# A change to a kernel

A Trainium2 kernel in raw Bass. Each change is traced through the code before it is run; then its result is given, and at the end why.

## The inputs

From the reference program:

~~~python
D_MODEL = 1024
BATCH = 1
SEQ = 256
DEPTH = 2
CTX_LEN = 256
GRID_W = 64
HEAD_DIM = 64
ROPE_THETA = 10000.0
EPS = 1e-6
NEG_INF = -1e30
D_FF = 2816
N_BRANCH = 4
BRANCH_W = 256
WA_Q_HEADS = 4
WA_KV_HEADS = 2
WA_WINDOW = 128
WA_BLOCK = 128
NA_HEADS = 4
NA_ROWS = 8
NA_COLS = 16
NA_QCOLS = 16
NA_KCOLS = 32
GA_Q_HEADS = 4
GA_KV_HEADS = 2
GA_BLOCK = 128
SSM_HEADS = 4
SSM_HEAD_DIM = 64
SSM_GROUPS = 2
SSM_STATE = 128
SSM_CONV = 5
SSM_CHUNK = 128
SSM_INNER = SSM_HEADS * SSM_HEAD_DIM
SSM_CONV_CH = SSM_INNER + 2 * SSM_GROUPS * SSM_STATE
IN_SIZES = (WA_Q_HEADS * HEAD_DIM, WA_KV_HEADS * HEAD_DIM, WA_KV_HEADS * HEAD_DIM,
            NA_HEADS * HEAD_DIM, NA_HEADS * HEAD_DIM, NA_HEADS * HEAD_DIM,
            GA_Q_HEADS * HEAD_DIM, GA_KV_HEADS * HEAD_DIM, GA_KV_HEADS * HEAD_DIM,
            SSM_INNER, SSM_CONV_CH, 2 * SSM_HEADS,
            N_BRANCH * D_MODEL)
kernel_name = 'hybrid_flow_backbone'
~~~

The reference program's inputs, by name, type and shape:

~~~text
x: float32 [1, 256, 1024]
c: float32 [1, 1024]
ctx: float32 [1, 256, 1024]
c_ctx: float32 [1024]
w_mod: float32 [2, 1024, 9216]
b_mod: float32 [2, 9216]
norm_ffn1: float32 [2, 1024]
ffn1_w_gate: float32 [2, 1024, 2816]
ffn1_w_up: float32 [2, 1024, 2816]
ffn1_w_down: float32 [2, 2816, 1024]
norm_mix: float32 [2, 1024]
w_in: float32 [2, 1024, 6920]
b_gate: float32 [2, 4096]
attn_sink: float32 [2, 4]
na_rpb: float32 [2, 4, 15, 31]
qk_norm_q: float32 [2, 64]
qk_norm_k: float32 [2, 64]
ssm_conv_w: float32 [2, 5, 768]
ssm_conv_b: float32 [2, 768]
ssm_dt_bias: float32 [2, 2, 4]
ssm_a_log: float32 [2, 2, 4]
ssm_d: float32 [2, 4]
ssm_norm: float32 [2, 256]
w_branch: float32 [2, 4, 256, 1024]
w_out: float32 [2, 1024, 1024]
norm_ffn2: float32 [2, 1024]
ffn2_w_gate: float32 [2, 1024, 2816]
ffn2_w_up: float32 [2, 1024, 2816]
ffn2_w_down: float32 [2, 2816, 1024]
final_norm: float32 [1024]
~~~

## The kernel

This version passes the check below. Parts that the changes do not touch are left out, as marked.

~~~python
from contextlib import ExitStack
import numpy as np
import concourse.bass as bass
from concourse import mybir
F32 = mybir.dt.float32
F32R = mybir.dt.float32r
ALU = mybir.AluOpType
ACT = mybir.ActivationFunctionType
AX_X = mybir.AxisListType.X
P = 128
LAYERS = 2
D = 1024
DC = D // P
LAT, CTX = 256, 256
TOK = LAT + CTX
FF = 2816
HD = 64
# ... lines 18 to 45 left out
CONST_COLS = {}
# ... lines 47 to 54 left out
def constants():
    c = np.zeros((P, CONSTS), np.float32)
    def put(name, a):
        lo, hi = CONST_COLS[name]
        c[:a.shape[0], lo:hi] = a
# ... lines 60 to 84 left out
    pos = np.arange(LAT)
    axes = np.stack([pos // GRID_W, pos % GRID_W], 0).astype(np.float32)
# ... lines 87 to 97 left out
class Signal:
    def __init__(self, nc, ctx, name, values, by=1):
        self.sem = ctx.enter_context(nc.semaphore(name))
        self.name, self.values, self.by, self.count = name, values, by, 0
    def done(self, ins, step=None):
# ... lines 103 to 107 left out
    def wait(self, eng, step):
        eng.wait_ge(self.sem, self.values.get((self.name, step), self.by))
class Unit:
    def __init__(self, kind, rows, dmas):
        self.kind, self.rows, self.dmas = kind, rows, dmas
SLOTS = 4
SLOT_ROWS = 10
PARTS = [(0, 8), (8, 8), (16, 6)]
# ... lines 116 to 119 left out
PORTIONS = {(0, "in"): (0, 2 * DC, (0,), ()), (0, "gate"): (2 * DC, 3 * DC, (), (0,)), (0, "rest"): (3 * DC, 9 * DC, (1, 2), (1, 2)),
            (1, "in"): (0, 3 * DC, (0,), (0,)), (1, "rest"): (3 * DC, 9 * DC, (1, 2), (1, 2))}
def plan_units():
    units, first = [], {}
    def stage(name, n, kind, rows, dmas=1):
        first[name] = len(units)
        units.extend(Unit(kind, rows, dmas) for _ in range(n))
    for l in range(LAYERS):
        if l == 0:
            stage("mod", MOD_FIRST, "mod", DC)
        for ffn in (1, 2):
            if ffn == 2:
                stage(("in", l), IN_CHUNKS, "product", DC)
                stage(("merge", l), 4 * DC, "product", DC + 2, 2)
                stage(("out", l), DC, "product", DC)
            for part, (_, n) in enumerate(PARTS):
                first["up", l, ffn, part] = len(units)
                for _ in range(2 * n):
                    if (l, ffn, part) in MOD_AT:
                        units.extend(Unit("mod", DC, 1) for _ in range(MOD_AT[l, ffn, part][2]))
                    units.append(Unit("product", DC, 1))
                stage(("down", l, ffn, part), DC, "product", n)
    count, products = [0] * SLOTS, 0
    for u, unit in enumerate(units):
        unit.slot = u % SLOTS
        count[unit.slot] += 16 * unit.dmas
        unit.loaded = count[unit.slot]
        unit.product = products
        products += unit.kind == "product"
    return units, first
def build(nc, values, x, c, ctx_tokens, c_ctx, w_mod, b_mod, norm_ffn1, ffn1_w_gate, ffn1_w_up, ffn1_w_down,
# ... lines 151 to 154 left out
    product_units = [u for u, unit in enumerate(units) if unit.kind == "product"]
    ffn_weights = {1: (ffn1_w_gate, ffn1_w_up, ffn1_w_down), 2: (ffn2_w_gate, ffn2_w_up, ffn2_w_down)}
    with ExitStack() as ctx:
        def sb(name, shape, dt=F32, where=ctx):
            return where.enter_context(nc.sbuf_tensor(name, shape, dt))
        def signal(name, by=1):
            return Signal(nc, ctx, name, values, by)
# ... lines 162 to 165 left out
        w_hi = [sb(f"w_hi{s}", [P, SLOT_ROWS, P], F32R) for s in range(2)]
        w_lo = [sb(f"w_lo{s}", [P, SLOT_ROWS, P], F32R) for s in range(2)]
# ... lines 168 to 192 left out
        tokf = sb("tokf", [P, 4, 8])
        tokb = sb("tokb", [P, 4, 8])
        nct = sb("nct", [P, 4, 8])
        tct = sb("tct", [P, 2, 8])
        tot = sb("tot", [P, 8])
        wdt_raw = sb("wdt_raw", [P, DC, 8])
        wdt_hi = sb("wdt_hi", [P, DC, 8], F32R)
        wdt_lo = sb("wdt_lo", [P, DC, 8], F32R)
        with ExitStack() as region:
            inner_hi = sb("inner_hi", [P, 8, TOK], F32R, region)
            inner_lo = sb("inner_lo", [P, 8, TOK], F32R, region)
        with ExitStack() as region:
            Q = sb("Q", [P, 8, TOK], F32, region)
            with ExitStack() as mixer:
                K = sb("K", [P, 14, TOK], F32, mixer)
                v_tok = sb("v_tok", [P, 4, 4 * P], F32, mixer)
                x_tok = sb("x_tok", [P, 4, 2 * P], F32, mixer)
                k_swap = sb("k_swap", [P, 2, TOK], F32, mixer)
            with ExitStack() as merge:
                y_hi = sb("y_hi", [P, 8, TOK], F32R, merge)
                y_lo = sb("y_lo", [P, 8, TOK], F32R, merge)
        with ExitStack() as region:
            x_in = sb("x_in", [P, 4, D], F32, region)
            pack1 = sb("pack1", [P, LAYERS, P], F32, region)
            cond_in = sb("cond_in", [2 * DC, P], F32, region)
            pack2 = sb("pack2", [PACK2, LAYERS, P], F32, region)
            out_rows = sb("out_rows", [P, 2, D], F32, region)
        bias_rows = nc.dram_tensor("bias_rows", (LAYERS, 4, 2 * ROWS - 1, GRID_W, P), F32, kind="Internal").ap()
        mod_rows = nc.dram_tensor("mod_rows", (LAYERS, 2, 4, MOD_CHUNKS * P), F32, kind="Internal").ap()
        bank = [ctx.enter_context(nc.psum_tensor(f"bank{b}", [P, TOK], F32)) for b in range(8)]
        def const(name):
            lo, hi = CONST_COLS[name]
            return cst[:, lo:hi]
        def chunk(c):
            return Q[:, QCHUNKS.index(c)] if c in QCHUNKS else K[:, KCHUNKS.index(c)]
        loaded = [ctx.enter_context(nc.semaphore(f"loaded{s}")) for s in range(SLOTS)]
# ... lines 229 to 234 stand in the diff
        inner_lo_made = ctx.enter_context(nc.semaphore("inner_lo_made"))
        added = ctx.enter_context(nc.semaphore("added"))
        gate_done = ctx.enter_context(nc.semaphore("gate_done"))
        gated = ctx.enter_context(nc.semaphore("gated"))
        branch_added = ctx.enter_context(nc.semaphore("branch_added"))
        mod_copied = ctx.enter_context(nc.semaphore("mod_copied"))
        mod_stored = ctx.enter_context(nc.semaphore("mod_stored"))
        mod_loads = signal("mod_loads", 16)
        mod_turned = signal("mod_turned")
        start_loads = signal("start_loads", 16)
        const_loads = signal("const_loads", 16)
        cond_loads = signal("cond_loads", 16)
        pack_loads = signal("pack_loads", 16)
        layer_loads = signal("layer_loads", 16)
        bias_loads = signal("bias_loads", 16)
        rows_written = signal("rows_written", 16)
        out_stored = signal("out_stored", 16)
        pe_start = signal("pe_start")
        start_copied = signal("start_copied")
        cond_ready = signal("cond_ready")
        vectors = signal("vectors")
        squares = signal("squares")
        sums = signal("sums")
        roots = signal("roots")
        normed = signal("normed")
        h_hi_made = signal("h_hi_made")
        h_made = signal("h_made")
        act_chain = signal("act_chain")
        dve_chain = signal("dve_chain")
        pool_chain = signal("pool_chain")
        projected = signal("projected")
        prep_done = signal("prep_done")
        prep_read = signal("prep_read")
        prepared = signal("prepared")
        act_read = signal("act_read")
        act_prepared = signal("act_prepared")
# ... lines 271 to 278 left out
        y_stored = signal("y_stored")
# ... lines 280 to 288 left out
        y_made = signal("y_made")
# ... lines 290 to 307 left out
        def first_part(last_layer, t):
            per = 1 if last_layer else 2
            return t // per if t % per == 0 else None
        def second_part(last_layer, t):
            per = 1 if last_layer else 2
            return t // per if t % per == per - 1 else None
# ... lines 314 to 330 left out
        block = ctx.enter_context(nc.Block())
        def tokens(l, name):
            return LAT if l == LAYERS - 1 and name in ("q", "merge", "ffn2") else TOK
        def in_tokens(l, c):
            return tokens(l, "q") if c in QCHUNKS or c >= SC_ else TOK
# ... lines 336 to 339 left out
        for l in range(LAYERS):
            for ffn in (1, 2):
                for part, (_, n) in enumerate(PARTS):
# ... lines 343 to 370 left out
        def _(sp):
            def columns(w, l, col, rows=None, row0=0):
                v = w[l].rearrange("(c p) n -> p c n", p=P)
                if rows is not None:
                    v = v[:, row0:row0 + rows, :]
                return v[:, :, bass.ds(col, P)]
            def load(u, i, per, *sources):
                unit = units[u]
                if u >= SLOTS or not isinstance(i, int):
                    old = units[u - SLOTS + per[0]]
                    if old.kind == "mod":
                        sp.wait_ge(unit_done, u - SLOTS + 1 + i * per[0])
                    else:
                        sp.wait_ge(lo_made, old.product - per[1] + 1 + i * per[1])
                for rows, src in sources:
                    sp.dma_start(raw[unit.slot][:, rows[0]:rows[1], :], src).then_inc(loaded[unit.slot], 16)
# ... lines 387 to 398 left out
            for l in range(LAYERS):
                if l == 0:
                    stage(first["mod"], MOD_FIRST, lambda j: [((0, DC), columns(w_mod, 0, j * P))])
                for ffn in (1, 2):
                    wg, wu, wd = ffn_weights[ffn]
                    if ffn == 2:
                        for pos, col in enumerate(IN_ORDER):
                            load(first["in", l] + pos, 0, (0, 0), ((0, DC), columns(w_in, l, col * P)))
                        u0 = first["merge", l]
                        def merge_unit(k, d, i):
                            load(u0 + k, i, (SLOTS, SLOTS) if not isinstance(i, int) else (0, 0),
                                 ((0, DC), columns(w_in, l, GATE_COL + k * D + d * P)),
                                 ((DC, DC + 2), w_branch[l, k].rearrange("(c p) n -> p c n", p=P)[:, :, bass.ds(d * P, P)]))
                        for k in range(4):
                            merge_unit(k, 0, 0)
                        with sp.Fori(1, DC) as d:
                            for k in range(4):
                                merge_unit(k, d, d)
                        stage(first["out", l], DC, lambda j: [((0, DC), columns(w_out, l, j * P))])
                    for part, (c0, n) in enumerate(PARTS):
                        u0 = first["up", l, ffn, part]
                        extra = MOD_AT.get((l, ffn, part))
                        ahead = extra[2] if extra else 0
                        step = 1 + ahead
                        def turn_loads(i, per):
                            for j in range(4):
                                for q in range(ahead):
                                    load(u0 + step * j + q, i, per, ((0, DC), columns(
                                        w_mod, extra[0], i * (4 * ahead * P) + (extra[1] + ahead * j + q) * P)))
                                load(u0 + step * j + step - 1, i, per,
                                     ((0, DC), columns((wg, wu)[j % 2], l, i * (2 * P) + (c0 + j // 2) * P)))
                        turn_loads(0, (0, 0))
                        with sp.Fori(1, n // 2) as i:
                            turn_loads(i, (4 * step, 4))
                        stage(first["down", l, ffn, part], DC, lambda j: [((0, n), columns(wd, l, j * P, n, c0))])
            for t in range(2):
                start_copied.wait(sp, ("out", t))
                out_stored.done(sp.dma_start(out[0, t * P:(t + 1) * P, :], out_rows[:, t, :]), t)
            out_stored.wait(sp, 1)
        def split_hi(act, n, i=0, per=(0, 0)):
            if n >= len(product_units):
                return
# ... lines 441 to 453 stand in the diff
            body(0)
            if n_turns > 2:
                with eng.Fori(1, n_turns - 1) as i:
                    body(i)
            if n_turns > 1:
                body(n_turns - 1)
        def at(u0, j, i, step=1):
            j = step * j + step - 1
            return (u0 + 4 * step * i + j, 0, (0, 0)) if isinstance(i, int) else (u0 + j, i, (4 * step, 4))
        def step_of(l, ffn, part):
            return 1 + MOD_AT[l, ffn, part][2] if (l, ffn, part) in MOD_AT else 1
        mod_first = {"start": 0}
        n_mod = MOD_FIRST // 4
        for key in sorted(MOD_AT):
            mod_first[key] = n_mod
            n_mod += PARTS[key[2]][1] // 2 * MOD_AT[key][2]
        mod_first["end"] = n_mod
        portion_fours = {(0, "in"): MOD_FIRST // 4, (0, "gate"): mod_first[0, 1, 1], (0, "rest"): mod_first[0, 2, 0],
# ... lines 472 to 490 stand in the diff
                for step in range(DC + 2):
                    for which, ((u, _, _), k) in enumerate(((a, step), (b, step - 2))):
                        if not 0 <= k < DC:
                            continue
                        if which == 0:
                            h_made.wait(pe, (*key, k))
# ... lines 497 to 503 stand in the diff
                            if which == 0 and between:
                                between()
            def h_rhs(n):
                return lambda k: (h_hi[:, k, 0:n], h_lo[:, k, 0:n])
            def sum_square(key, n, k):
                squares.wait(pe, (key, k))
                mm = pe.matmul(bank[6][:, 0:n], const("ones"), wa[:, k % 2, 0:n], start=(k == 0), stop=(k == DC - 1))
                sums.done(mm, (key, k))
            def modulation(u, i, per, j, m):
                unit = units[u]
                pe.wait_ge(loaded[unit.slot], unit.loaded + i * (16 * per[0] // SLOTS))
                if j == 0 and m is not None:
                    pe.wait_ge(mod_copied, m)
                for k in range(DC):
                    rows = slice(32 * (k % 4), 32 * (k % 4) + 32)
                    mm = pe.matmul(bank[7][rows, j * P:(j + 1) * P], cact[:, k, :], raw[unit.slot][:, k, :],
                                   start=(k < 4), stop=(k >= 4))
                mm.then_inc(unit_done, 1)
            def turn_modulation(l, portion):
                mod_loads.wait(pe, (l, portion))
                r0, r1, _, _ = PORTIONS[l, portion]
                n = r1 - r0
                pe.wait_ge(mod_copied, portion_fours[l, portion])
                for s in range(2):
                    for j in range(4):
                        mm = pe.matmul(bank[7][:, s * MOD_CHUNKS + r0:s * MOD_CHUNKS + r1], scores_flat[0:n, (4 * s + j) * P:(4 * s + j + 1) * P],
                                       const("ident")[0:n, 0:n], start=(j == 0), stop=(j == 3))
                mod_turned.done(mm, (l, portion))
            def up(l, ffn, part, n):
                u0, c0 = first["up", l, ffn, part], inner_first[l, ffn, part]
                step = step_of(l, ffn, part)
                if (ffn, part) == (1, 0):
                    vectors.wait(pe, (l, "in"))
                if (l, ffn, part) == (0, 1, 1):
                    vectors.wait(pe, (0, "gate"))
                def body(i):
                    start = 0
                    if part == 0 and isinstance(i, int) and i == 0:
                        m0 = mod_first.get((l, ffn, part))
                        if step == 2:
                            modulation(u0, 0, (0, 0), 0, m0)
                        for j in range(2):
                            pe.wait_ge(silu_done if j == 0 else inner_made, c0)
                        first_pair(at(u0, 0, 0, step), at(u0, 1, 0, step), n, (l, ffn),
                                   (lambda: modulation(u0 + 2, 0, (0, 0), 1, m0)) if step == 2 else None)
                        start = 2
                    for j in range(start, 4):
                        u, ii, per = at(u0, j, i, step)
                        for q in range(step - 1):
                            index = (step - 1) * j + q
                            modulation(u - (step - 1) + q, ii, per, index % 4, i * (step - 1) + (mod_first[l, ffn, part] + index // 4))
# ... lines 555 to 561 stand in the diff
                if key and d > 0:
                    sum_square(key, n, d - 1)
                for args in next_modulation(l, name, d):
                    turn_modulation(*args)
                if key and d == DC - 1:
                    sum_square(key, n, d)
            def down(l, ffn, part, n):
                u0, a0 = first["down", l, ffn, part], add_first[l, (ffn, part)]
                rows = PARTS[part][1]
                last = inner_first[l, ffn, part] + rows
# ... lines 572 to 579 stand in the diff
                    n = in_tokens(l, NORMED[i])
                    if i > 0:
                        act_read.wait(pe, (l, "qk", i - 1))
                    squares.wait(pe, (l, "qk", i))
                    mm = pe.matmul(bank[5][:, 0:n], const("blockones"), wa[:, i % 2, 0:n], start=True, stop=True)
                elif step == "rope":
                    c = ROTATED[i]
                    if i >= 2:
                        prep_read.wait(pe, (l, "rope", i - 2))
                    if c in NORMED:
                        prepared.wait(pe, (l, "qk", NORMED.index(c)))
                    else:
                        projected.wait(pe, (l, c))
                    mm = pe.matmul(bank[6 + i % 2][:, 0:LAT], const("rot"), chunk(c)[:, 0:LAT], start=True, stop=True)
                elif step == "swap":
                    c = SWAPPED[i]
                    prepared.wait(pe, (l, "rope", ROTATED.index(c)))
                    if c == CK:
                        act_read.wait(pe, (l, "qk", 2))
                    else:
                        prep_read.wait(pe, (l, "v", 3))
                    mm = pe.matmul(bank[5][:, :], const("swap"), chunk(c), start=True, stop=True)
                elif step == "v":
                    if i == 0:
                        act_prepared.wait(pe, (l, "swap", 1))
                    else:
                        prep_read.wait(pe, (l, "v", i - 1))
                    projected.wait(pe, (l, VCHUNKS[i]))
                    for t in range(4):
                        mm = pe.transpose(bank[5][:, t * P:(t + 1) * P], chunk(VCHUNKS[i])[:, t * P:(t + 1) * P], const("ident"))
                elif step == "dt":
                    prepared.wait(pe, (l, "wdt"))
                    for k in range(DC):
                        pe.matmul(bank[4][0:8, :], wdt_hi[:, k, :], h_hi[:, k, :], start=(k == 0), stop=False)
                        pe.matmul(bank[4][0:8, :], wdt_hi[:, k, :], h_lo[:, k, :], start=False, stop=False)
                        mm = pe.matmul(bank[4][0:8, :], wdt_lo[:, k, :], h_hi[:, k, :], start=False, stop=(k == DC - 1))
                elif step == "x":
# ... lines 617 to 651 left out
                start_loads.wait(pe, "all")
                for l in range(LAYERS):
                    pe.transpose(bank[0][:, l * P:(l + 1) * P], pack1[:, l, :], const("ident"))
                for l in range(LAYERS):
                    mm = pe.transpose(bank[0][:, 256 + l * PACK2:256 + (l + 1) * PACK2], pack2[:, l, :], const("ident")[0:PACK2, 0:PACK2])
                pe_start.done(mm, "packs")
            for l in range(LAYERS):
                last_layer = l == LAYERS - 1
                if l == 0:
                    cond_ready.wait(pe, "c")
                    cleared.wait(pe, "all")
                    for i in range(MOD_FIRST // 4):
                        for j in range(4):
                            modulation(*at(first["mod"], j, i), j, i or None)
                        if i == 1:
                            turn_packs()
                        for k in start_chunks(i):
                            if k == 0:
                                pack_loads.wait(pe, "all")
                            if k >= 3:
                                start_copied.wait(pe, ("x", k - 3))
                            for t in range(4):
                                mm = pe.transpose(bank[1 + k % 3][:, t * P:(t + 1) * P], x_in[:, t, k * P:(k + 1) * P], const("ident"))
                            pe_start.done(mm, ("x", k))
                            if k > 0:
                                sum_square((0, 1), TOK, k - 1)
                    sum_square((0, 1), TOK, DC - 1)
                    turn_modulation(0, "in")
                for part in range(len(PARTS)):
                    up(l, 1, part, TOK)
                    down(l, 1, part, TOK)
                u0 = first["in", l]
                for pos, c in enumerate(IN_ORDER):
                    if pos >= 4:
                        projected.wait(pe, (l, IN_ORDER[pos - 4]))
                    if pos == 0:
                        const_loads.wait(pe, "all")
# ... lines 689 to 695 stand in the diff
                n_tasks = len(tasks)
                n = tokens(l, "q")
                def mix(job):
                    br, h, st, _ = tasks[2 * job]
                    if job >= 1:
                        y_stored.wait(pe, (l, job - 1))
                    turned_copied.wait(pe, (l, 2 * job + 1))
                    row = HD * (h % 2)
                    v0 = value_column(br, h)
                    tiles = range(4) if st == 0 else range(2, 4)
                    for t in tiles:
                        mm = pe.matmul(bank[4][row:row + HD, 0:LAT], v_tok[:, t, v0:v0 + HD], turned_probs[job % 2][:, t, :],
                                       start=(t == tiles[0]), stop=(t == tiles[-1]))
                    mixed.done(mm, (l, job))
                def spread_sums(h, r):
                    if h > 0 or r > 0:
                        spread.wait(pe, (l, h - 1 + r, 1 - r))
                    mm = pe.matmul(bank[6][:, :], const("sel")[0:8, (4 * r + h) * P:(4 * r + h + 1) * P], dt_t[:, :],
                                   start=True, stop=True)
                    cum_spread.done(mm, (l, h, r))
                for t in range(n_tasks + 5):
                    head = spread_head(first_part(last_layer, t))
                    if t == 0:
                        projected.wait(pe, (l, IN_ORDER[-1]))
                        act_prepared.wait(pe, (l, "swap", 0))
                        prepared.wait(pe, (l, "cumtok", 0))
                    if head is not None:
                        spread_sums(head, 0)
                    if t < n_tasks:
                        br, h, st, qt = tasks[t]
                        if t >= 2:
                            exped.wait(pe, (l, t - 2))
                        row = HD * (h % 2)
                        q = chunk((AQ, BQ, CQ)[br] + h // 2)[row:row + HD, st * LAT + qt * P:st * LAT + (qt + 1) * P]
                        if br == 1:
                            k = chunk(BK + h // 2)
                        elif h // 2 == h % 2:
# ... lines 733 to 738 left out
                    if 2 <= t < n_tasks + 2:
# ... lines 740 to 745 left out
                        turned.done(mm, (l, s))
                    if t % 2 == 0 and 0 <= (t - 4) // 2 < n_tasks // 2:
                        mix((t - 4) // 2)
                    slot = second_part(last_layer, t)
                    head = spread_head(slot)
                    if head is not None:
                        spread_sums(head, 1)
                    found = source_step(behind(slot, 1))
                    if found:
                        step, h, s = found
                        nn = n if s >= 2 else LAT
                        if step > 0:
                            weighed.wait(pe, (l, step - 1))
                        g = h // 2
                        mm = pe.matmul(bank[5][:, 0:nn], chunk(SB_ + g)[:, s * P:(s + 1) * P], chunk(SC_ + g)[:, 0:nn], start=True, stop=True)
                        cb_done.done(mm, (l, step))
                    found = source_step(behind(slot, 2))
                    if found:
                        step, h, s = found
                        nn = n if s >= 2 else LAT
                        if step == 8:
                            ssm_read.wait(pe, (l, "y", 0))
                        weighed.wait(pe, (l, step))
                        row = HD * (h % 2)
                        mm = pe.matmul(bank[7][row:row + HD, 0:nn], x_tok[:, s, h * HD:(h + 1) * HD], weighed_by[step % 2][:, 0:nn],
                                       start=(step % 4 == 0), stop=(step % 4 == 3))
                        ssm_done.done(mm, (l, step))
                for g in range(2):
                    squares.wait(pe, (l, "ssm", g))
                    mm = pe.matmul(bank[6][:, 0:n], const("ones"), wa[:, g, 0:n], start=(g == 0), stop=(g == 1))
                prep_done.done(mm, (l, "ssm"))
                u0 = first["merge", l]
                g0 = l * 4 * DC
                turned_copied.wait(pe, (l, n_tasks - 1))
                def merge_turn(d):
                    straight = isinstance(d, int)
                    for k in range(4):
# ... lines 783 to 805 stand in the diff
                    up(l, 2, part, n)
                    down(l, 2, part, n)
            for t in range(2):
                for half in range(2):
                    for k in range(4 * half, 4 * half + 4):
                        if t == 0:
                            normed.wait(pe, ("final", k))
                        mm = pe.transpose(bank[2 * t + half][:, (k % 4) * P:(k % 4 + 1) * P], X[:, k, t * P:(t + 1) * P], const("ident"))
                    pe_start.done(mm, ("out", t, half))
        @block.scalar
        def _(act):
            def square(key, n, k):
                if k >= 2:
                    sums.wait(act, (key, k - 2))
                squares.done(act.activation(wa[:, k % 2, 0:n], X[:, k, 0:n], ACT.Square), (key, k))
            def root(key, psum_signal, step, psum, dst, scale):
                psum_signal.wait(act, step)
                roots.done(act.activation(dst, psum, ACT.Sqrt, bias=eps_col[0:psum.shape[0], 0:1], scale=scale), key)
            def norm_block(l, which, n, mod_i):
                root((l, which), sums, ((l, which), DC - 1), bank[6][:, 0:n], rstd[:, 0:n], 1.0 / D)
                vectors.wait(act, (l, "in" if mod_i == 0 else "rest"))
                for k in range(DC):
                    normed.wait(act, (l, which, k))
                    for st in streams(n):
                        cols = slice(st * LAT, (st + 1) * LAT)
                        ins = act.activation(h_hi[:, k, cols], wa[:, k % 2, cols], ACT.Identity,
                                             bias=mod[:, 3 * mod_i * DC + k, st:st + 1])
                    h_hi_made.done(ins, (l, which, k))
            def up(l, ffn, part, n):
                u0, c0 = first["up", l, ffn, part], inner_first[l, ffn, part]
                n0 = units[u0].product
                step = step_of(l, ffn, part)
                def body(i):
                    straight = isinstance(i, int)
                    for j in range(4):
                        _, ii, per = at(u0, j, i, step)
                        c = c0 + j // 2
# ... lines 843 to 845 left out
                        split_hi(act, n0 + j + 2 + (4 * i if straight else 0), ii, per)
                        if j % 2 == 0:
                            act.wait_ge(unit_done, u0 + step * (j + 1) + i * (4 * step))
                            if not (straight and c + 2 * i < 2):
                                act.wait_ge(inner_made, i * 2 + (c - 1))
                            act.activation(wa[:, (j // 2) % 2, 0:n], bank[j][:, 0:n], ACT.Silu).then_inc(silu_done, 1)
                        if j % 2 == 1:
                            act.wait_ge(inner_made, i * 2 + (c + 1))
                            act.activation(inner_hi[:, bass.ds(i * 2 + j // 2, 1), 0:n], wb[:, (j // 2) % 2:(j // 2) % 2 + 1, 0:n],
                                           ACT.Copy).then_inc(inner_hi_made, 1)
                turns(act, PARTS[part][1] // 2, body)
            def copy_modulation(done, m):
                act.wait_ge(unit_done, done)
# ... lines 859 to 861 left out
            def block_splits(l, name, u0):
                key, n = next_norm(l, name)
                for d in range(DC):
                    if key and d == 0:
                        act.activation(early_root[:, n_roots[key]:n_roots[key] + 1], eps_col[:, 0:1], ACT.Sqrt)
                    split_hi(act, units[u0].product + d + 2)
# ... lines 868 to 870 left out
            def prepare(l, step, i):
                if step == "square":
                    c = NORMED[i]
                    n = in_tokens(l, c)
# ... lines 875 to 878 left out
                elif step == "qk":
                    n = in_tokens(l, NORMED[i])
# ... lines 881 to 887 left out
                elif step == "conv" and i > 0 or step == "convend":
                    j = i if step == "convend" else i - 1
                    m = in_tokens(l, XS + j)
# ... lines 891 to 925 left out
            for l in range(LAYERS):
# ... lines 927 to 951 left out
                for pos, c in enumerate(IN_ORDER):
                    n = in_tokens(l, c)
                    split_hi(act, units[u0 + pos].product + 2)
                    act.wait_ge(unit_done, u0 + pos + 1)
                    src = bank[pos % 4][:, 0:n]
# ... lines 957 to 966 left out
                    for step, i in PREP.get(pos, ()):
# ... lines 968 to 970 left out
                n_tasks = len(tasks)
                def store_y(job):
                    br, h, st, _ = tasks[2 * job]
                    row = HD * (h % 2)
                    mixed.wait(act, (l, job))
                    y_stored.done(act.activation(chunk((AQ, BQ, CQ)[br] + h // 2)[row:row + HD, st * LAT:(st + 1) * LAT],
# ... lines 977 to 982 left out
                for t in range(n_tasks + 5):
# ... lines 984 to 997 left out
                    if t < n_tasks:
# ... lines 999 to 1008 left out
                    if 2 <= t < n_tasks + 2:
                        s = t - 2
                        _, _, st, qt = tasks[s]
# ... lines 1012 to 1017 left out
                    if t % 2 == 1 and 0 <= (t - 5) // 2 < n_tasks // 2:
# ... lines 1019 to 1033 left out
                for g in range(2):
                    skipped.wait(act, (l, g))
                    squares.done(act.activation(wa[:, g, 0:n], chunk(Z + g)[:, 0:n], ACT.Square), (l, "ssm", g))
                weighed.wait(act, (l, 15))
                y_stored.wait(act, (l, n_tasks // 2 - 1))
                for b, c in enumerate(QCHUNKS):
                    if b == 2:
                        root((l, "ssm"), prep_done, (l, "ssm"), bank[6][:, 0:n], rstd[:, 0:n], 1.0 / 256)
                    if c == Z:
                        ssm_out.wait(act, (l, 1))
                    y_hi_made.done(act.activation(y_hi[:, b, 0:n], chunk(c)[:, 0:n], ACT.Copy), (l, b))
                u0 = first["merge", l]
                n0, g0 = units[u0].product, l * 4 * DC
                def merge_turn(d):
                    straight = isinstance(d, int)
                    for k in range(4):
                        _, ii, per = at(u0, k, d)
                        split_hi(act, n0 + k + 2 + (4 * d if straight else 0), ii, per)
                        act.wait_ge(unit_done, u0 + k + 1 + d * 4)
                        if not (straight and d == 0 and k < 2):
# ... lines 1054 to 1057 left out
                for k in range(DC):
                    act.wait_ge(branch_added, 3 * (l * DC + k + 1))
                    if k == 0:
                        act.wait_ge(unit_done, first["out", l])
                    h_hi_made.done(act.activation(h_hi[:, k, 0:n], Q[:, k, 0:n], ACT.Copy), (l, "merged", k))
# ... lines 1063 to 1075 left out
        def _(dve):
            def link(ins):
                dve_link(dve, ins)
            def split_h(key, n, source, k):
                h_hi_made.wait(dve, (*key, k))
                h_made.done(dve.tensor_tensor(h_lo[:, k, 0:n], source, h_hi[:, k, 0:n].bitcast(F32), ALU.subtract), (*key, k))
            def norm_block(l, which, n, mod_i):
                key = (l, which)
                roots.wait(dve, key)
                link(dve.reciprocal(rstd[:, 0:n], rstd[:, 0:n]))
                for k in range(DC + 1):
                    if k < DC:
                        if k >= 2:
                            h_hi_made.wait(dve, (l, which, k - 2))
                            h_made.wait(dve, (l, which, k - 2))
# ... lines 1091 to 1095 left out
                    if k >= 1:
# ... lines 1097 to 1104 left out
                        h_made.done(ins, (l, which, j))
            def up(l, ffn, part, n):
                u0, c0 = first["up", l, ffn, part], inner_first[l, ffn, part]
                n0 = units[u0].product
                step = step_of(l, ffn, part)
                def body(i):
                    straight = isinstance(i, int)
                    for j in range(4):
                        _, ii, per = at(u0, j, i, step)
                        c = c0 + j // 2
                        b = (j // 2) % 2
                        split_lo(dve, n0 + j + 2 + (4 * i if straight else 0), ii, per)
                        if j % 2 == 1:
                            dve.wait_ge(unit_done, u0 + step * (j + 1) + i * (4 * step))
                            dve.wait_ge(silu_done, i * 2 + (c + 1))
                            if not (straight and c + 2 * i < 2):
                                dve.wait_ge(inner_lo_made, i * 2 + (c - 1))
                            dve.tensor_tensor(wb[:, b, 0:n], bank[j][:, 0:n], wa[:, b, 0:n], ALU.mult).then_inc(inner_made, 1)
                        if j % 2 == 1:
                            dve.wait_ge(inner_hi_made, i * 2 + (c + 1))
                            at_chunk = bass.ds(i * 2 + j // 2, 1)
                            dve.tensor_tensor(inner_lo[:, at_chunk, 0:n], wb[:, b:b + 1, 0:n],
                                              inner_hi[:, at_chunk, 0:n].bitcast(F32), ALU.subtract).then_inc(inner_lo_made, 1)
                turns(dve, PARTS[part][1] // 2, body)
            def add_block(l, name, u0, n, gate_i):
                for d in range(DC):
                    split_lo(dve, units[u0 + d].product + 2)
                    for args in next_modulation(l, name, d):
                        modulation_vectors(*args)
                    dve.wait_ge(unit_done, u0 + d + 1)
# ... lines 1135 to 1156 left out
            def prepare(l, step, i):
                if step in ("v", "rope", "x", "tok", "cum", "tot", "cumtok"):
                    prep_done.wait(dve, (l, step, i))
                if step == "conv":
                    nn = in_tokens(l, XS + i)
# ... lines 1162 to 1175 left out
                elif step == "qk":
                    c = NORMED[i]
                    n = in_tokens(l, c)
# ... lines 1179 to 1216 left out
            for l in range(LAYERS):
                for g in range(2):
                    for half in range(2):
                        rows = slice(half * HD, (half + 1) * HD)
                        head = 4 * l + 2 * g + half
                        ins = dve.tensor_copy(skip_w[rows, l, g:g + 1], skip_all[rows, head:head + 1])
            link(ins)
            for l in range(LAYERS):
# ... lines 1225 to 1242 left out
                for pos in range(IN_CHUNKS):
                    split_lo(dve, units[u0 + pos].product + 2)
                    for step, i in PREP.get(pos, ()):
# ... lines 1246 to 1250 left out
                n_tasks = len(tasks)
                for t in range(n_tasks + 5):
# ... lines 1253 to 1265 left out
                    if t < n_tasks:
# ... lines 1267 to 1279 left out
                    if 1 <= t <= n_tasks:
# ... lines 1281 to 1311 left out
                for b, c in enumerate(QCHUNKS):
                    if b == 2:
                        roots.wait(dve, (l, "ssm"))
# ... lines 1315 to 1320 left out
                    y_made.done(dve.tensor_tensor(y_lo[:, b, 0:nq], chunk(c)[:, 0:nq], y_hi[:, b, 0:nq].bitcast(F32), ALU.subtract), (l, b))
                y_made.wait(dve, (l, 7))
                u0 = first["merge", l]
                n0, g0 = units[u0].product, l * 4 * DC
                def merge_turn(d):
                    straight = isinstance(d, int)
                    for k in range(4):
                        _, ii, per = at(u0, k, d)
                        split_lo(dve, n0 + k + 2 + (4 * d if straight else 0), ii, per)
                        dve.wait_ge(unit_done, u0 + k + 1 + d * 4)
                        dve.wait_ge(gate_done, d * 4 + (g0 + k + 1))
                        merged = Q[:, bass.ds(d, 1), 0:nq]
# ... lines 1333 to 1335 left out
                        if k == 1 and not (straight and d == 0):
                            dve.wait_ge(branch_added, d * 3 + 3 * l * DC)
                        dve.tensor_tensor(merged if k == 0 else work, gate, branch, ALU.mult).then_inc(gated, 1)
                        if k > 0:
# ... lines 1340 to 1342 left out
                            dve.tensor_tensor(merged, merged, work, ALU.add).then_inc(branch_added, 1)
                turns(dve, DC, merge_turn)
                for k in range(DC):
                    split_h((l, "merged"), nq, Q[:, k, 0:nq], k)
# ... lines 1347 to 1352 left out
            roots.wait(dve, "final")
# ... lines 1354 to 1358 left out
        def _(pool):
# ... lines 1360 to 1367 left out
            def load_modulation(l, portion):
                pool.wait_ge(mod_stored, 32 * portion_fours[l, portion])
                r0, r1, _, _ = PORTIONS[l, portion]
                if portion != "in":
                    mod_turned.wait(pool, (l, "gate" if (l, portion) == (0, "rest") else "in"))
                elif l > 0:
                    y_made.wait(pool, (l - 1, 7))
                mod_loads.done(pool.dma_start(scores_flat[0:r1 - r0, :].rearrange("r (q c) -> r q c", c=P),
                                              mod_rows[l].rearrange("s j (r c) -> r (s j) c", c=P)[r0:r1]), (l, portion))
            def small_loads(l):
                if l > 0:
                    y_made.wait(pool, (l - 1, 7))
# ... lines 1380 to 1425 left out
_INS = ['x', 'c', 'ctx', 'c_ctx', 'w_mod', 'b_mod', 'norm_ffn1', 'ffn1_w_gate', 'ffn1_w_up', 'ffn1_w_down',
# ... lines 1427 to 1430 left out
def kernel(**inputs):
# ... lines 1432 to 1438 left out
    for _ in range(2):
# ... lines 1440 to 1446 left out
~~~

## The check

Each version is built for the chip and then run in the instruction-level simulator with its race detector on. The run must end, and the outputs must be finite and agree with the reference within bounds. A version can fail by a data race, a semaphore race, a deadlock, NaN or inf, wrong values, a read of memory that it has not written, or a refusal by the build. The simulator fills memory that was never written with NaN and refuses most reads of bytes that still belong to an earlier tile.

## Change 1, to the kernel above

~~~diff
--- before.py
+++ after.py
@@ -229,6 +229,7 @@
         unit_done = ctx.enter_context(nc.semaphore("unit_done"))
         hi_made = ctx.enter_context(nc.semaphore("hi_made"))
         lo_made = ctx.enter_context(nc.semaphore("lo_made"))
+        hi_used = ctx.enter_context(nc.semaphore("hi_used"))
         silu_done = ctx.enter_context(nc.semaphore("silu_done"))
         inner_made = ctx.enter_context(nc.semaphore("inner_made"))
         inner_hi_made = ctx.enter_context(nc.semaphore("inner_hi_made"))
@@ -441,13 +442,16 @@
             unit = units[product_units[n]]
             act.wait_ge(loaded[unit.slot], unit.loaded + i * (16 * unit.dmas * per[0] // SLOTS))
             if n >= 2:
-                act.wait_ge(unit_done, product_units[n - 2] + 1 + i * per[0])
+                act.wait_ge(hi_used, n - 1 + i * per[1])
+                act.wait_ge(lo_made, n - 1 + i * per[1])
             act.activation(w_hi[n % 2][:, 0:unit.rows, :], raw[unit.slot][:, 0:unit.rows, :], ACT.Copy).then_inc(hi_made, 1)
         def split_lo(dve, n, i=0, per=(0, 0)):
             if n >= len(product_units):
                 return
             unit = units[product_units[n]]
             dve.wait_ge(hi_made, n + 1 + i * per[1])
+            if n >= 2:
+                dve.wait_ge(unit_done, product_units[n - 2] + 1 + i * per[0])
             dve.tensor_tensor(w_lo[n % 2][:, 0:unit.rows, :], raw[unit.slot][:, 0:unit.rows, :],
                               w_hi[n % 2][:, 0:unit.rows, :].bitcast(F32), ALU.subtract).then_inc(lo_made, 1)
         def turns(eng, n_turns, body):
@@ -472,19 +476,23 @@
                          (1, "in"): mod_first[1, 1, 0], (1, "rest"): mod_first["end"]}
         @block.tensor
         def _(pe):
-            def product(u, i, per, psum, rows, rhs, before=None, row0=0, signal_it=True):
+            def product(u, i, per, *terms):
                 unit = units[u]
+                s = unit.product % 2
+                pe.wait_ge(hi_made, unit.product + 1 + i * per[1])
+                for psum, row0, rows, rhs, before in terms:
+                    for k in range(rows):
+                        if before:
+                            before(k)
+                        hi, lo = rhs(k)
+                        pe.matmul(psum, w_hi[s][:, row0 + k, :], hi, start=(k == 0), stop=False)
+                        mm = pe.matmul(psum, w_hi[s][:, row0 + k, :], lo, start=False, stop=False)
+                mm.then_inc(hi_used, 1)
                 pe.wait_ge(lo_made, unit.product + 1 + i * per[1])
-                s = unit.product % 2
-                for k in range(rows):
-                    if before:
-                        before(k)
-                    hi, lo = rhs(k)
-                    pe.matmul(psum, w_hi[s][:, row0 + k, :], hi, start=(k == 0), stop=False)
-                    pe.matmul(psum, w_hi[s][:, row0 + k, :], lo, start=False, stop=False)
-                    mm = pe.matmul(psum, w_lo[s][:, row0 + k, :], hi, start=False, stop=(k == rows - 1))
-                if signal_it:
-                    mm.then_inc(unit_done, 1)
+                for psum, row0, rows, rhs, _ in terms:
+                    for k in range(rows):
+                        mm = pe.matmul(psum, w_lo[s][:, row0 + k, :], rhs(k)[0], start=False, stop=(k == rows - 1))
+                mm.then_inc(unit_done, 1)
             def first_pair(a, b, n, key, between=None):
                 for u, i, per in (a, b):
                     pe.wait_ge(lo_made, units[u].product + 1 + i * per[1])
@@ -497,7 +505,9 @@
                         s = units[u].product % 2
                         psum, hi, lo = bank[which][:, 0:n], h_hi[:, k, 0:n], h_lo[:, k, 0:n]
                         pe.matmul(psum, w_hi[s][:, k, :], hi, start=(k == 0), stop=False)
-                        pe.matmul(psum, w_hi[s][:, k, :], lo, start=False, stop=False)
+                        mm = pe.matmul(psum, w_hi[s][:, k, :], lo, start=False, stop=False)
+                        if k == DC - 1:
+                            mm.then_inc(hi_used, 1)
                         mm = pe.matmul(psum, w_lo[s][:, k, :], hi, start=False, stop=(k == DC - 1))
                         if k == DC - 1:
                             mm.then_inc(unit_done, 1)
@@ -555,7 +565,7 @@
                         if not (isinstance(i, int) and i == 0):
                             read = silu_done if j % 2 == 0 else inner_made
                             pe.wait_ge(read, i * 2 + (c0 + j // 2 - 1))
-                        product(*at(u0, j, i, step), bank[j][:, 0:n], DC, h_rhs(n))
+                        product(*at(u0, j, i, step), (bank[j][:, 0:n], 0, DC, h_rhs(n), None))
                 turns(pe, PARTS[part][1] // 2, body)
             def between(l, name, d):
                 key, n = next_norm(l, name)
@@ -572,8 +582,8 @@
                 for d in range(DC):
                     if a0 + d >= 2:
                         pe.wait_ge(added, a0 + d - 1)
-                    product(u0 + d, 0, (0, 0), bank[4 + d % 2][:, 0:n], rows, lambda k: (inner_hi[:, k, 0:n], inner_lo[:, k, 0:n]),
-                            (lambda k: pe.wait_ge(inner_lo_made, last - rows + k + 1)) if d == 0 else None)
+                    product(u0 + d, 0, (0, 0), (bank[4 + d % 2][:, 0:n], 0, rows, lambda k: (inner_hi[:, k, 0:n], inner_lo[:, k, 0:n]),
+                                                (lambda k: pe.wait_ge(inner_lo_made, last - rows + k + 1)) if d == 0 else None))
                     between(l, (ffn, part), d)
             def prepare(l, step, i):
                 if step == "qk":
@@ -689,7 +699,7 @@
                         pe.wait_ge(inner_made, inner_first[l, 1, 2] + PARTS[2][1])
                         first_pair((u0, 0, (0, 0)), (u0 + 1, 0, (0, 0)), TOK, (l, "mix"))
                     if pos >= 2:
-                        product(u0 + pos, 0, (0, 0), bank[pos % 4][:, 0:in_tokens(l, c)], DC, h_rhs(in_tokens(l, c)))
+                        product(u0 + pos, 0, (0, 0), (bank[pos % 4][:, 0:in_tokens(l, c)], 0, DC, h_rhs(in_tokens(l, c)), None))
                     for step, i in PREP.get(pos, ()):
                         prepare(l, step, i)
                 tasks = attention_tasks(last_layer)
@@ -783,23 +793,23 @@
                         if not (straight and d == 0):
                             pe.wait_ge(gated, d * 4 + (g0 + k - 3))
                         u, ii, per = at(u0, k, d)
-                        product(u, ii, per, bank[k][:, 0:n], DC, h_rhs(n), signal_it=False)
-                        if straight and d == 0:
-                            y_made.wait(pe, (l, 2 * k + 1))
-                            if k == 0:
-                                y_stored.wait(pe, (l, n_tasks // 2 - 1))
-                            if k == 2:
-                                roots.wait(pe, (l, "ssm"))
-                        product(u, ii, per, bank[4 + k][:, 0:n], 2, lambda c: (y_hi[:, 2 * k + c, 0:n], y_lo[:, 2 * k + c, 0:n]),
-                                row0=DC)
+                        def before(c):
+                            if straight and d == 0:
+                                y_made.wait(pe, (l, 2 * k + c))
+                                if c == 0 and k == 0:
+                                    y_stored.wait(pe, (l, n_tasks // 2 - 1))
+                                if c == 0 and k == 2:
+                                    roots.wait(pe, (l, "ssm"))
+                        product(u, ii, per, (bank[k][:, 0:n], 0, DC, h_rhs(n), None),
+                                (bank[4 + k][:, 0:n], DC, 2, lambda c: (y_hi[:, 2 * k + c, 0:n], y_lo[:, 2 * k + c, 0:n]), before))
                 turns(pe, DC, merge_turn)
                 u0, a0 = first["out", l], add_first[l, "out"]
                 for d in range(DC):
                     pe.wait_ge(added, a0 + d - 1)
                     if d == 0:
                         pe.wait_ge(gated, g0 + 4 * DC)
-                    product(u0 + d, 0, (0, 0), bank[4 + d % 2][:, 0:n], DC, h_rhs(n),
-                            (lambda k: h_made.wait(pe, (l, "merged", k))) if d == 0 else None)
+                    product(u0 + d, 0, (0, 0), (bank[4 + d % 2][:, 0:n], 0, DC, h_rhs(n),
+                                                (lambda k: h_made.wait(pe, (l, "merged", k))) if d == 0 else None))
                     between(l, "out", d)
                 n = tokens(l, "ffn2")
                 for part in range(len(PARTS)):
~~~

### Trace

1. The hunks in order.
   - Semaphore `hi_used` is new.
   - `split_hi` swaps its wait on `unit_done` for waits on `hi_used` and `lo_made`. It writes `w_hi[n % 2]`.
   - `split_lo` gains a wait on `unit_done`. It writes `w_lo[n % 2]`.
   - `product` takes terms. All `w_hi` matmuls run first, then the wait on `lo_made`, then all `w_lo` matmuls.
   - `first_pair` increments `hi_used` once per unit.
   - The `up` (banks 0-3), `down` (4, 5), "in" (0-3) and "out" (4, 5) calls are re-spelled.
   - The merge joins its two products (banks k and 4+k) and moves its waits into `before(c)`.

2. How is `hi_used` counted? `product` increments it once, on the last `w_hi` matmul of the last term. `first_pair` increments it at `k == DC - 1` for a (step 7) and for b (step 9), so in product order. Modulation units increment only `unit_done`. After product p the count is therefore p+1, and the wait `n - 1` means that product n-2 has finished its hi pass. TensorE is the only incrementer. The Trainium skill's TensorE page states that matmuls start and complete in program order, so one increment on the last matmul covers those before it.

3. Loop values. In `up`, `at` gives `per = (4*step, 4)` and `split_hi` gets n = n0+j+2.
   - At register i=1, j=0 the wait is hi_used >= n0+1+4, which is product n0+4, turn 1's own j=0: two before the one being split.
   - The straight first and last bodies pass 4*i inside n and `per=(0, 0)`; i=0 gives n0+j+1.
   - In `split_lo`, `product_units[n-2]+1` is u0+step*j+step, and i*4*step is added. With step 2, j=1, i=1 that is u0+4+8, the end of unit u0+11. That unit is the product at index 2*1+1 of turn 1.
   - The merge has step 1 and `per = (4, 4)`, which agrees likewise.

4. Is `w_hi[n%2]` free when ScalarE overwrites it? Its readers for n-2 are the hi pass and the VectorE subtract. `hi_used >= n-1` closes the first, `lo_made >= n-1` the second. The lo pass reads only `w_lo`. In `first_pair` the last `w_hi` read of a unit is the matmul that carries the increment.

5. Is `w_lo[n%2]` free when VectorE overwrites it? The order used to pass through `hi_made`, which no longer implies it. The added `dve.wait_ge(unit_done, product_units[n - 2] + 1 ...)` supplies it directly. `raw` is still released to the DMA by `lo_made`, after the ScalarE read (through `hi_made`) and the VectorE read.

6. Can the new waits form a cycle? Take the merge at d=0.
   - ScalarE at k=0 splits n0+2 and needs hi_used n0+1, hence the hi pass of product n0 with both terms. That needs `y_made` 0 and 1, which VectorE makes before its merge turns from `y_hi` already written by ScalarE.
   - ScalarE at k=2 splits n0+4 and needs lo_made n0+3, which is the VectorE split at k=0. That needs hi_made n0+3 (ScalarE k=0) and unit_done of product n0, whose lo half was made during the "in" stage.
   - VectorE at k=1 follows gate_done from ScalarE k=0.
   
   Each dependency points to earlier work. ScalarE formerly waited for whole products, a stronger condition, so its new waits add no later event. No cycle appears.

7. TensorE now writes PSUM before `lo_made`. Did any bank rely on that wait to protect its previous reader?
   - `up`, bank j, turn i: the wait is 2i+c0+j//2-1. For j=0 it demands silu index c0+2i-2 done, the previous use; j=1 does the same on `inner_made`.
   - First turn of parts 1 and 2: there is no such wait, but the preceding `down` waits up to inner_lo_made = last. That implies every silu and multiply of the previous part.
   - Part 0: `first_pair` waits `h_made`, and for layer 0 the norm needs X copied out of banks 1-3. For ffn 2, "out" waited on all of `gated`.

8. `down` and "out" at d wait for added a0+d-1, covering output index a0+d-2, the same bank. "out" at d=0 also waits gated g0+4*DC for the merge's banks 4 and 5. "in" at pos>=4 waits `projected` of pos-4. Positions 2 and 3 follow the full `inner_made` wait that precedes `first_pair`.

9. Merge, d=0, banks k: k=2's hi pass may start before VectorE reaches its merge split. Could attention reads of banks 0-3 remain? `turned_copied.wait(pe, (l, n_tasks - 1))` stands before the merge. The score and transpose lines are partly left out, but the last copied transpose follows its exp. Nothing printed leaves a reader open.

10. Banks 4+k at d=0. `before(0)` runs ahead of the first branch matmul.
    - Bank 4 is emptied by ScalarE's `y_stored`, waited at k=0.
    - Bank 5's last reads are the weighings, which ScalarE waits for (`weighed` 15) before making `y_hi`; `y_made` follows that.
    - Bank 6 is read by the ssm root: `roots` is waited at k=2, c=0.
    - Bank 7's ssm result goes into the skipped and squared values ahead of the ssm root, so `y_made` 6 comes later.
    
    For d>0 the `gated` wait precedes both terms. The first wait is now y_made 2k instead of 2k+1. Is chunk 2k+1 read too early? `before(1)` waits 2k+1 before its matmuls, and the lo pass runs after both.

11. PSUM accumulation. Each term starts its bank with `start=(k == 0)` in the hi pass, and all later matmuls use start=False. The two merge groups are open together. The Trainium skill's PSUM page says that a first_mm clears bits only in its own bank and quadrants; banks k and 4+k differ. No other matmul falls between a product's passes, because `before` only waits. `stop` falls on the last lo matmul. The three partial products per row are all summed.

12. Are operands overwritten under the later lo pass? It reads `h_hi`, `inner_hi` and `y_hi`.
    - ScalarE rewrites `h_hi` for "merged" after unit_done reaches first["out"], so after every merge lo pass.
    - A norm rewrites it after the final `sums`, issued behind the last product.
    - `inner_hi` is rewritten after `inner_made`, which VectorE gives only after a later unit's `unit_done`.

13. ScalarE lost an implicit wait for TensorE. Its printed consumers keep their own: silu and "in" wait unit_done, merge waits unit_done u0+k+1, and `square` waits sums. Lines such as 868-870 are left out and cannot be judged. The lambdas and `before` capture k and d but are called at once, so no late binding occurs. New operands keep their dtypes, shapes and engines.

14. Weighing: no fault survives. The riskiest new access is ScalarE refilling `w_hi[n % 2]` before the lo pass of n-2 is done. The pair of waits `hi_used, n - 1` and `lo_made, n - 1` closes it, with the new `unit_done` wait in `split_lo` guarding `w_lo`. What remains open is a hidden line that leaned on the old wait. The forecast is a pass.

Verdict before the run: it passes the check (chance of passing: 90 in 100).

### Result

The version passed the check.

## Why change 1 passed

A near version failed with a data race:

~~~text
RaceCondition: Single-core race (core 0)
WRITE(w_hi0) without proper synchronization with prior op READ(w_hi0) which is DVE instruction #293, but this WRITE is only synchronized with DVE instructions through #292.
Prior Instruction I-17363 : DVE TensorTensor wait:S[unit_done]>=147 out=[dt.float32r@w_lo0_set:[[1280, 128], [1, 1024]]] in=[dt.float32@raw0_set:[[1280, 128], [1, 1024]], dt.float32@w_hi0_set:[[1280, 128], [1, 1024]]] op=AluOpType.subtract  update:S[lo_made]++1
[cut]
~~~

From that version to this one:

~~~diff
--- before.py
+++ after.py
@@ -444,4 +444,5 @@
             if n >= 2:
                 act.wait_ge(hi_used, n - 1 + i * per[1])
+                act.wait_ge(lo_made, n - 1 + i * per[1])
             act.activation(w_hi[n % 2][:, 0:unit.rows, :], raw[unit.slot][:, 0:unit.rows, :], ACT.Copy).then_inc(hi_made, 1)
         def split_lo(dve, n, i=0, per=(0, 0)):
~~~

The easiest place to break was the refill of `w_hi[n % 2]` in `split_hi`. Two engines read that buffer: TensorE in the hi pass, and VectorE in `split_lo`, whose subtract takes `w_hi[n % 2]...bitcast(F32)` as an input.

Before the change, `product` waited for `lo_made` before its first matmul, so `unit_done` for product n-2 implied that both readers were finished. Now, in `product`, `hi_used` rises before the `lo_made` wait, so it need not cover VectorE's subtract of that product. `act.wait_ge(lo_made, n - 1 + i * per[1])` supplies the VectorE half: the subtract carries that increment, and n-1 increments cover products 0 to n-2.

The near version differs only by that line. Its message names WRITE(w_hi0) against the READ by DVE #293, a TensorTensor that subtracts `w_hi0` from `raw0` into `w_lo0` and updates `lo_made`. The write is synchronized only through #292. The writing instruction is cut; it is likely the ScalarE Copy in `split_hi`.

The deciding rule, that a refill must be ordered after every reader of the buffer, comes from the message and the code. `w_lo` has its own guard, the added `unit_done` wait in `split_lo`; dropping that one is not run.

On a chip. No chip run of this version is shown, and a pass in the simulator leaves that open.

The trace in hindsight. The forecast was right. Step 4 decided it: it lists both readers of `w_hi` and closes each with its own wait, and the near version's message confirms the VectorE one.

The counts hold on recount: `hi_used` reaches n0+5 for product n0+4, the unit u0+11 in step 3, the merge waits n0+1 and n0+3 in step 6, and first-pair steps 7 and 9.

Steps 9, 10 and 13 rest partly on left-out lines: the score and transpose code, the bank 7 reads, and hidden ScalarE consumers. The pass settles those doubts for the simulator only.

To carry over. When a wait on a full completion is replaced by an earlier partial signal, list every engine that reads the buffer being refilled and check that each reader is still proved finished before the refill, by a wait of its own or by implication, including readers the old signal covered only by implication.
